# A change to a kernel

A Trainium2 kernel in Tile. Each change is traced through the code before it is run; then its result is given, and at the end why.

## The inputs

From the reference program:

~~~python
D_MODEL = 1024
BATCH = 1
SEQ = 256
DEPTH = 2
HEAD_DIM = 64
A_Q_HEADS = 8
A_KV_HEADS = 2
WINDOW = 128
B_HEADS = 8
WIN_ROWS = 8
WIN_COLS = 16
QCOLS = 16
KCOLS = QCOLS + WIN_COLS
C_Q_HEADS = 8
C_KV_HEADS = 2
A_Q = A_Q_HEADS * HEAD_DIM
A_KV = A_KV_HEADS * HEAD_DIM
B_W = B_HEADS * HEAD_DIM
C_Q = C_Q_HEADS * HEAD_DIM
C_KV = C_KV_HEADS * HEAD_DIM
BRANCH_WIDTH = A_Q
N_BRANCH = 3
IN_SIZES = (A_Q, A_KV, A_KV, B_W, B_W, B_W, C_Q, C_KV, C_KV, N_BRANCH * D_MODEL)
N_IN = A_Q + 2 * A_KV + 3 * B_W + C_Q + 2 * C_KV + N_BRANCH * D_MODEL
D_FF = 2816
META = 16
BLOCK = 128
PAD_FRONT = BLOCK - META
GRID_W = 64
ROPE_THETA = 10000.0
EPS = 1e-6
NEG = -1e30
kernel_name = "hybrid_gated_window_neighbourhood_axial_encoder"
_drawn_inputs = setup_inputs
def setup_inputs(seed: int = 0) -> dict:
    key = jax.random.key(seed)
    ks = jax.random.split(key, 17)
    f32 = jnp.float32
    def nrm(k, shape, scale):
        return jax.random.normal(k, shape, f32) * scale
    def gain(k, shape):
        return 1.0 + 0.02 * jax.random.normal(k, shape, f32)
    return {
        "x": nrm(ks[0], (BATCH, SEQ, D_MODEL), 1.0),
        "meta_tokens": nrm(ks[1], (META, D_MODEL), 1.0),
        "ffn1_norm": gain(ks[2], (DEPTH, D_MODEL)),
        "ffn1_w_in": nrm(ks[3], (DEPTH, D_MODEL, 2 * D_FF), D_MODEL ** -0.5),
        "ffn1_w_out": nrm(ks[4], (DEPTH, D_FF, D_MODEL), D_FF ** -0.5),
        "mix_norm": gain(ks[5], (DEPTH, D_MODEL)),
        "w_in": nrm(ks[6], (DEPTH, D_MODEL, N_IN), D_MODEL ** -0.5),
        "sink_a": nrm(ks[7], (DEPTH, A_Q_HEADS), 0.5),
        "rpb_b": nrm(ks[8], (DEPTH, B_HEADS, 2 * WIN_ROWS - 1, 2 * WIN_COLS - 1), 0.1),
        "qnorm_c": gain(ks[9], (DEPTH, HEAD_DIM)),
        "knorm_c": gain(ks[10], (DEPTH, HEAD_DIM)),
        "w_branch": nrm(ks[11], (DEPTH, N_BRANCH, BRANCH_WIDTH, D_MODEL), BRANCH_WIDTH ** -0.5),
        "w_out": nrm(ks[12], (DEPTH, D_MODEL, D_MODEL), D_MODEL ** -0.5),
        "ffn2_norm": gain(ks[13], (DEPTH, D_MODEL)),
        "ffn2_w_in": nrm(ks[14], (DEPTH, D_MODEL, 2 * D_FF), D_MODEL ** -0.5),
        "ffn2_w_out": nrm(ks[15], (DEPTH, D_FF, D_MODEL), D_FF ** -0.5),
        "final_norm": gain(ks[16], (D_MODEL,)),
    }
def setup_inputs(seed=0):
    import zlib
    import numpy as np
    out = dict(_drawn_inputs(seed))
    spreads = {}
    factors = {'ffn1_norm': 4.481,
     'mix_norm': 8.0,
     'sink_a': 8.0,
     'rpb_b': 4.945,
     'qnorm_c': 8.0,
     'knorm_c': 8.0,
     'ffn2_norm': 4.929,
     'final_norm': 2.86}
    for name, (base, spread) in spreads.items():
        noise = np.random.default_rng([zlib.crc32(name.encode()), seed]).standard_normal(out[name].shape)
        drawn = base * np.exp(spread * noise) if base else spread * noise
        out[name] = __import__('jax').numpy.asarray(drawn.astype(out[name].dtype))
    for name, factor in factors.items():
        out[name] = (out[name] * factor).astype(out[name].dtype)
    return out
~~~

## The kernel

This version passes the check below. Parts that the changes do not touch are left out, as marked.

~~~python
import math
from contextlib import ExitStack
import numpy as np
import concourse.bass as bass
import concourse.tile as tile
from concourse import mybir
from concourse._compat import with_exitstack
F32 = mybir.dt.float32
F32R = mybir.dt.float32r
AF = mybir.ActivationFunctionType
ALU = mybir.AluOpType
AX = mybir.AxisListType.X
PSUM = bass.MemoryType.PSUM
D = 1024
DFF = 2816
DEPTH = 2
META = 16
GRID = 256
T = GRID + META
ROWS, COLS = 4, 64
HD = 64
EPS = 1e-6
NEG = -1e30
A_Q, A_KV = 0, 512
B_Q, B_K, B_V = 768, 1280, 1792
C_Q, C_KV = 2304, 2816
GATES = 3072
def _constants():
# ... lines 29 to 35 left out
    def angles(position, freq_index, dim):
        inv = (10000.0 ** (-(np.arange(0, dim, 2) / dim))).astype(np.float32)
        return (position[None, :].astype(np.float32) * inv[freq_index][:, None]).astype(np.float32)
# ... lines 39 to 46 left out
    def window(qpos):
        ok = (np.abs(qpos[:, None] - pos[None, :]) <= 128) | ~grid[None, :]
        return np.where(ok, 0.0, NEG)
    mask_a = [window(pos[i * 128:(i + 1) * 128]) for i in range(2)]
    mask_am = window(np.tile(pos[GRID:], 8))
    mask_b = []
    for i in range(2):
        qc = 32 * i + 31 - p // ROWS
        kc = np.tile(24 * i + np.arange(40), ROWS)
        start = np.clip(qc - 8, 0, COLS - 16)
        ok = (kc[None, :] >= start[:, None]) & (kc[None, :] < start[:, None] + 16)
        mask_b.append(np.concatenate([np.where(ok, 0.0, NEG), np.zeros((128, META))], axis=1))
# ... lines 59 to 71 left out
def encoder_kernel(ctx: ExitStack, tc: tile.TileContext, x, meta_tokens, ffn1_norm, ffn1_w_in, ffn1_w_out,
# ... lines 73 to 75 left out
    PE, ACT, DVE, POOL = nc.tensor, nc.scalar, nc.vector, nc.gpsimd
    _, where = _constants()
    NCONST = consts.shape[1]
    RAW, SPLIT, PTS = 4, 4, 4
    const = ctx.enter_context(tc.tile_pool(name="const", bufs=1))
    big = ctx.enter_context(tc.tile_pool(name="big", bufs=1))
    wts = ctx.enter_context(tc.tile_pool(name="wts", bufs=2))
    sb = ctx.enter_context(tc.tile_pool(name="sb", bufs=2))
    ps = ctx.enter_context(tc.tile_pool(name="ps", bufs=1, space=PSUM))
    counter = [0]
    def nm(s):
        counter[0] += 1
        return f"{s}{counter[0]}"
    def scr():
        return sb.tile([128, 2, T], F32, name=nm("scr"), tag="scr", bufs=5)
    def acc_tile():
        return ps.tile([128, 2, 512], F32, name=nm("acc"), tag="acc", bufs=2)
    def bank(tag, bufs=1):
        return ps.tile([128, 512], F32, name=nm(tag), tag=tag, bufs=bufs)
    def bc(ap, n):
        return ap[:, None, :].to_broadcast([ap.shape[0], n, ap.shape[1]])
    flip_copy = [0]
    def late_dma(dst, src):
        tc.keep_in_program_order(nc.sync.dma_start(dst, src))
    def evac(dst, src):
        flip_copy[0] ^= 1
        if flip_copy[0]:
            ACT.copy(dst, src)
        else:
            DVE.tensor_copy(dst, src)
    cst = const.tile([128, NCONST], F32, name="cst")
    n_id = where["ident"][1]
    ACT.dma_start(cst[:, :n_id], consts[:, :n_id])
    def C(name):
        a, b = where[name]
        return cst[:, a:b]
    ident, heads = C("ident"), C("heads")
    ones = const.tile([128, 128], F32, name="ones")
    POOL.memset(ones, 1.0)
    h = big.tile([128, 8, T], F32, name="h")
    def wide():
        return sb.tile([128, 4, T], F32, name=nm("p"), tag="p", bufs=3)
    def qk(*shape, dt=F32):
        n = math.prod(shape)
        t = sb.tile([128, 1408], dt, name=nm("qk"), tag="qk", bufs=6)[:, :n]
        names = " ".join("abcd"[:len(shape)])
        return t.rearrange(f"p ({names}) -> p {names}", **dict(zip("abcd", shape)))
    norm1 = sb.tile([128, 128], F32, name="norm1", tag="dg", bufs=2)[:16]
    ACT.dma_start(norm1, ffn1_norm.rearrange("l (k p) -> (l k) p", p=128))
    pt = bank("s", 3)
    for _ in range(10):
# ... lines 127 to 130 left out
    for half in range(2):
# ... lines 132 to 135 left out
    gcol = const.tile([128, 60], F32, name="gcol")
# ... lines 137 to 142 left out
    def load_pair(j):
        pt = bank("s", 3)
        for i in range(2):
            for k in range(2):
                c0 = (2 * j + k) * 128
                PE.transpose(pt[:, (2 * i + k) * 128:(2 * i + k + 1) * 128], x_nat[i][:, c0:c0 + 128], ident)
        hv = h[:, 2 * j:2 * j + 2, :GRID].rearrange("p k (c r) -> p k r c", r=ROWS)
        pv = pt.rearrange("p (i k r c) -> p i k r c", i=2, k=2, r=2)
        ACT.copy(hv[:, :, 0:2, :], pv[:, 0])
        DVE.tensor_copy(hv[:, :, 2:4, :], pv[:, 1])
    gshuf = const.tile([128, 4], F32, name="gshuf")
    swap16 = [(i + 16) % 32 for i in range(32)]
    sink = const.tile([128, DEPTH, 8], F32, name="sink")
    in_mixer = [False]
    unit_no = [0]
    def lo_engine():
        unit_no[0] += 1
        return POOL if in_mixer[0] and unit_no[0] % 3 == 0 else DVE
    def unit(nk, loads, pairs=False):
        n = nk * 256
        raw = wts.tile([128, 1024], F32, name=nm("raw"), tag="raw", bufs=RAW)
        hi = wts.tile([128, 1024], F32R, name=nm("hi"), tag="hi", bufs=SPLIT)
        lo = wts.tile([128, 1024], F32R, name=nm("lo"), tag="lo", bufs=SPLIT)
        for dst, src in loads:
# ... lines 167 to 178 left out
    def plain(w, r0, nk, c0):
        units = []
        while nk:
            n = min(nk, 4)
            units.append(unit(n, [(lambda t, n=n: t.rearrange("p (k c) -> p k c", k=n),
                                   w[r0:r0 + n * 128, c0:c0 + 256].rearrange("(k p) c -> p k c", p=128))]))
            r0 += n * 128
            nk -= n
        return units
    def head_pairs(w, c0, half):
        units = []
        for r0 in (0, 512):
            loads = []
            for g in range(2):
                src = w[r0:r0 + 512, c0 + g * 256 + half * 128:c0 + g * 256 + half * 128 + 128]
                loads.append((lambda t, g=g: t.rearrange("p (k g c) -> p k g c", k=4, g=2)[:, :, g, :],
                              src.rearrange("(k p) c -> p k c", p=128)))
            units.append(unit(4, loads, pairs=True))
        return units
    def branch_rows(w, c0, paired):
        if not paired:
            return plain(w, 0, 4, c0)
        src = w[:, c0:c0 + 256].rearrange("(g t p) c -> g p t c", g=2, t=4)
        return [unit(4, [(lambda t, g=g: t[g * HD:(g + 1) * HD].rearrange("p (k c) -> p k c", k=4), src[g])
                         for g in range(2)])]
    def mm(acc, units, xh, xl, xk, n):
        rows = [(hi, lo, kk) for hi, lo in units for kk in range(hi.shape[1])]
        for k, (hi, lo, kk) in enumerate(rows):
            if isinstance(xh, list):
                rh, rl = xh[k // 4][:, k % 4, :n], xl[k // 4][:, k % 4, :n]
            else:
                rh, rl = xh[:, xk + k, :n], xl[:, xk + k, :n]
            for m in range(2):
                o = acc[:, m, :n]
                a, b = hi[:, kk, m * 128:(m + 1) * 128], lo[:, kk, m * 128:(m + 1) * 128]
                PE.matmul(o, a, rh, start=k == 0, stop=False)
                PE.matmul(o, a, rl, start=False, stop=False)
                PE.matmul(o, b, rh, start=False, stop=k == len(rows) - 1)
    def residual(mp, units, xh, xl, n, nxt):
        a = acc_tile()
        mm(a, units, xh, xl, 0, n)
        hv = h[:, 2 * mp:2 * mp + 2, :n]
        DVE.scalar_tensor_tensor(hv, a[:, :, :n], 0.5, hv, op0=ALU.mult, op1=ALU.add)
        if nxt is not None:
            nxt.pair(mp, n)
    def split(hi, lo, src):
        ACT.copy(hi, src)
        DVE.tensor_tensor(lo, src, hi.bitcast(F32), op=ALU.subtract)
    def rsqrt(dst, v, tmp):
        ACT.activation(dst, v, AF.Sqrt)
        DVE.reciprocal(dst, dst)
        DVE.tensor_tensor(tmp, dst, dst, op=ALU.mult)
        DVE.tensor_tensor(tmp, tmp, v, op=ALU.mult)
        DVE.tensor_scalar(tmp, tmp, -0.5, 1.5, op0=ALU.mult, op1=ALU.add)
        DVE.tensor_tensor(dst, dst, tmp, op=ALU.mult)
    class Norm:
        def __init__(self, g0):
            self.g0 = g0
            self.xh = big.tile([128, 8, T], F32R, name=nm("xh"), tag="xh")
            self.xl = big.tile([128, 8, T], F32R, name=nm("xl"), tag="xl")
            self.ss = big.tile([128, 2, T], F32, name=nm("ss"), tag="ss")
# ... lines 240 to 253 left out
        def finish(self, n):
            pt = bank("s", 3)
            for i in range(2):
                PE.matmul(pt[:, :n], ones, self.ss[:, i, :n], start=i == 0, stop=i == 1)
            r = big.tile([128, T], F32, name=nm("rstd"), tag="rstd", bufs=1)
            t = scr()
            DVE.tensor_scalar(t[:, 0, :n], pt[:, :n], 1.0 / D, EPS, op0=ALU.mult, op1=ALU.add)
            rsqrt(r[:, :n], t[:, 0, :n], t[:, 1, :n])
            return r
    def other_gains():
        grows = sb.tile([128, 128], F32, name="grows", tag="dg", bufs=2)[:44]
        for i, g in enumerate((mix_norm, ffn2_norm)):
            late_dma(grows[16 * i:16 * i + 16], g.rearrange("l (k p) -> (l k) p", p=128))
        late_dma(grows[32:40], final_norm.rearrange("(k p) -> k p", p=128))
        for i, g in enumerate((qnorm_c, knorm_c)):
            late_dma(grows[40 + 2 * i:42 + 2 * i].rearrange("l (r d) -> l r d", r=2),
                     g[:, None, :].to_broadcast([DEPTH, 2, HD]))
        pt = bank("pv")
        PE.transpose(pt[:, :44], grows, ident[:44, :44])
        DVE.tensor_copy(gcol[:, 16:], pt[:, :44])
        DVE.stream_shuffle(gshuf, gcol[:, 56:60], swap16)
    def ffn(w1, w2, norm, nxt, n, first=None):
        r = rb = None
        for half, (k0, nk) in enumerate(((0, 12), (12, 10))):
            hh = big.tile([128, 12, T], F32R, name=nm("hh"), tag="hh")
            hl = big.tile([128, 12, T], F32R, name=nm("hl"), tag="hl")
            for j in range(nk // 2):
# ... lines 281 to 286 left out
                mm(ua, plain(w1, 0, 8, DFF + (k0 + 2 * j) * 128), norm.xh, norm.xl, 0, n)
                g = scr()[:, :, :n]
                gate, up = ga[:, :, :n], ua[:, :, :n]
                if half == 0 and j == 0:
                    u = scr()[:, :, :n]
                    ACT.copy(g, gate)
                    ACT.copy(u, up)
                    gate, up = g, u
                DVE.tensor_tensor(g, gate, rb, op=ALU.mult)
# ... lines 296 to 298 left out
                split(hh[:, 2 * j:2 * j + 2, :n], hl[:, 2 * j:2 * j + 2, :n], g)
            if first and not half:
                other_gains()
            for mp in range(4):
                residual(mp, plain(w2, k0 * 128, nk, mp * 256), hh, hl, n, nxt if half else None)
    def small(shape=(128, 8)):
        return sb.tile(list(shape), F32, name=nm("sm"), tag="sm", bufs=14)
    def scores(p, i, s, den, mx, add, start, scale):
        n = s.shape[1]
        if scale is None:
            DVE.tensor_tensor_reduce(p[:, i, :n], s, add, -0.125, start, op0=ALU.add, op1=ALU.min,
                                     accum_out=mx[:, i:i + 1])
            ACT.activation(p[:, i, :n], p[:, i, :n], AF.Exp, bias=mx[:, i:i + 1], scale=-1.0,
                           accum_out=den[:, i:i + 1])
        else:
            DVE.tensor_reduce(mx[:, i:i + 1], s, axis=AX, op=ALU.max)
            DVE.tensor_scalar(mx[:, i:i + 1], mx[:, i:i + 1], scale, -1.0, op0=ALU.mult, op1=ALU.mult)
            ACT.activation(p[:, i, :n], s, AF.Exp, bias=mx[:, i:i + 1], scale=scale, accum_out=den[:, i:i + 1])
    def add_sinks(den, mx, sinks, n):
        e = small()
        DVE.tensor_tensor(e[:, :n], sinks, mx[:, :n], op=ALU.add)
        ACT.activation(e[:, :n], e[:, :n], AF.Exp)
        DVE.tensor_tensor(den[:, :n], den[:, :n], e[:, :n], op=ALU.add)
    def normalise(p, den):
        n = p.shape[1]
        DVE.reciprocal(den[:, :n], den[:, :n])
        DVE.tensor_tensor(p, p, den[:, :n, None].to_broadcast([128, n, p.shape[2]]), op=ALU.mult)
    def backwards(ap, blocks):
        return bass.AP(tensor=ap.tensor, offset=ap.offset + 127, ap=[list(ap.ap[0]), [128, blocks], [-1, 128]])
    def weighted(pv, vm, pmt, both, of_tile):
        for t in range(4 if vm is not None else 0):
            PE.matmul(pv[:, t * 128:(t + 1) * 128], vm[:, t * 128:(t + 1) * 128], pmt, start=t == 0, stop=False)
        for t, pts in enumerate(both):
            for kt in range(2):
                for g in range(2):
                    a, b = of_tile(t, g, kt, pts)
                    PE.matmul(pv[g * HD:(g + 1) * HD, t * 128:(t + 1) * 128], a, b,
                              start=vm is None and kt == 0, stop=kt == 1 and (vm is None or t == 3))
    def spread_meta(dst, src):
        DVE.tensor_tensor(dst, src, C("head_of")[:, :, None].to_broadcast([128, 8, HD]), op=ALU.mult)
    def v_prep(vt, meta_queries):
        vrep = sb.tile([128, 8, META], F32, name=nm("vrep"), tag="vrep", bufs=1)
        DVE.tensor_copy(vrep, vt[:, None, GRID:].to_broadcast([128, 8, META]))
        pt = bank("s", 3)
        for i in range(2):
            PE.transpose(pt[:, i * 128:(i + 1) * 128], vt[:, i * 128:(i + 1) * 128], ident)
        PE.transpose(pt[:, 256:384], vrep.rearrange("p a b -> p (a b)"), ident)
        v01 = sb.tile([128, 2, 128], F32, name=nm("v01"), tag="v01", bufs=2)
        DVE.tensor_copy(v01, pt[:, :256].rearrange("p (a b) -> p a b", a=2))
        vm = sb.tile([128, 8, HD], F32, name=nm("vm"), tag="vm", bufs=2)
        vv = pt[:, 256:384].rearrange("p (g d) -> p g d", g=2)
        for t in range(4):
            DVE.tensor_tensor(vm[:, 2 * t:2 * t + 2, :], vv,
                              C("head_of")[:, 2 * t:2 * t + 2, None].to_broadcast([128, 2, HD]), op=ALU.mult)
        v16 = None
        if meta_queries:
            PE.transpose(pt[:META, 384:512], vt[:, GRID:], ident)
            v16 = sb.tile([META, 128], F32, name=nm("v16"), tag="v16", bufs=1)
            DVE.tensor_copy(v16, pt[:META, 384:512])
        return v01, vm.rearrange("p h d -> p (h d)"), v16
    def grouped(br, q, kk, vt, oh, ol, masks, mask_m, sinks, sink_m, rq, meta_queries):
        v01, vm, v16 = v_prep(vt, meta_queries)
        if rq is None:
            nsink = small()
            DVE.tensor_scalar(nsink, sinks, -1.0, None, op0=ALU.mult)
        def products(qi, half, pm):
            p, mx, den = wide(), small(), small()
            for i in range(4):
                t, g = 2 * half + i // 2, i % 2
                s = bank("s", 3)[:, :T]
                PE.matmul(s, q[g * HD:(g + 1) * HD, t, qi * 128:(qi + 1) * 128], kk[g * HD:(g + 1) * HD, :],
                          start=True, stop=True)
                if rq is None:
                    scores(p, i, s, den, mx, masks[qi], nsink[:, 4 * g + t:4 * g + t + 1], None)
                else:
                    c = qi * 8 + 2 * t + g
                    scores(p, i, s, den, mx, None, None, rq[:, c:c + 1])
            if rq is None:
                e = small()
                DVE.tensor_copy(e[:, :4].rearrange("p (t g) -> p t g", g=2),
                                sinks.rearrange("p (g t) -> p t g", g=2)[:, 2 * half:2 * half + 2, :])
                add_sinks(den, mx, e[:, :4], 4)
            normalise(p[:, :, :GRID], den)
            DVE.tensor_tensor(pm[:, 4 * half:4 * half + 4], p[:, :, GRID:],
                              den[:, :4, None].to_broadcast([128, 4, META]), op=ALU.mult)
            return p
        def turned(p):
            both = []
            for t2 in range(2):
                pt = bank("s", 3)
                for g in range(2):
                    for kt in range(2):
                        PE.transpose(pt[:, (2 * g + kt) * 128:(2 * g + kt + 1) * 128],
                                     p[:, 2 * t2 + g, kt * 128:(kt + 1) * 128], ident)
                pts = sb.tile([128, 512], F32, name=nm("pts"), tag="pts", bufs=PTS)
                ACT.copy(pts, pt)
                both.append(pts)
            return both
        def values(qi, pm, both):
            pmt = sb.tile([128, 128], F32, name=nm("pmt"), tag="pmt", bufs=2)
            pt = bank("s", 3)
            PE.transpose(pt[:, :128], pm.rearrange("p a b -> p (a b)"), ident)
            DVE.tensor_copy(pmt, pt[:, :128])
            pv = bank("pv")
            weighted(pv, vm, pmt, both, lambda t, g, kt, pts: (
                v01[:, kt, g * HD:(g + 1) * HD], pts[:, (2 * g + kt) * 128:(2 * g + kt + 1) * 128]))
            sl = (slice(None), slice(4 * br, 4 * br + 4), slice(qi * 128, (qi + 1) * 128))
            split(oh[sl], ol[sl], pv.rearrange("p (t q) -> p t q", t=4))
        def meta_products():
            qm = sb.tile([128, 4, META], F32, name=nm("qm"), tag="qm", bufs=1)
            DVE.tensor_copy(qm, q[:, :, GRID:])
            qm = qm.rearrange("p t j -> p (t j)")
            s = bank("s", 3)[:, :T]
            for g in range(2):
                PE.matmul(s[g * HD:(g + 1) * HD, :], qm[g * HD:(g + 1) * HD, :], kk[g * HD:(g + 1) * HD, :],
                          start=True, stop=True)
            p = sb.tile([128, 1, T], F32, name=nm("pq"), tag="pq", bufs=1)
            den, mx = small(), small()
            nsm = None
            if rq is None:
                nsm = small()[:, :1]
                DVE.tensor_scalar(nsm, sink_m, -1.0, None, op0=ALU.mult)
            scores(p, 0, s, den, mx, mask_m, nsm, None if rq is None else rq[:, 16:17])
            if rq is None:
                add_sinks(den, mx, sink_m, 1)
            normalise(p[:, 0:1, :], den)
            return p
        last = None
        for qi in range(2):
            pm = sb.tile([128, 8, META], F32, name=nm("pm"), tag="pm", bufs=2)
            done = []
            for half in range(2):
                p = products(qi, half, pm)
                if last is not None:
                    last()
                yield
                last = lambda p=p, qi=qi, half=half, pm=pm, done=done: (
                    done.extend(turned(p)), values(qi, pm, done) if half else None)
        if meta_queries:
            p = meta_products()
        last()
        if not meta_queries:
            return
        yield
        pt = bank("s", 3)
        for kt in range(2):
            PE.transpose(pt[:, kt * 128:(kt + 1) * 128], p[:, 0, kt * 128:(kt + 1) * 128], ident)
        PE.transpose(pt[:META, 256:384], p[:, 0, GRID:], ident)
        pts = sb.tile([128, 512], F32, name=nm("pts"), tag="pts", bufs=PTS)
        evac(pts[:, :256], pt[:, :256])
        evac(pts[:META, 256:384], pt[:META, 256:384])
        pv = bank("pv")
        for g in range(2):
            o = pv[g * HD:(g + 1) * HD, :HD]
            for kt in range(2):
                PE.matmul(o, v01[:, kt, g * HD:(g + 1) * HD], pts[:, kt * 128 + g * HD:kt * 128 + (g + 1) * HD],
                          start=kt == 0, stop=False)
            PE.matmul(o, v16[:, g * HD:(g + 1) * HD], pts[:META, 256 + g * HD:256 + (g + 1) * HD],
                      start=False, stop=True)
        sl = (slice(None), slice(4 * br, 4 * br + 4), slice(GRID, T))
        split(oh[sl], ol[sl], pv[:, :4 * META].rearrange("p (t j) -> p t j", t=4))
    KB, KH = 176, 88
    def bias_load(l, qi):
        raw = qk(8, KB)
        POOL.memset(raw[:, :, 160:], 0.0)
        for a in range(4):
            for kr in range(4):
                off = l * 8 * 465 + (kr + a + 4) * 31 - (16 if qi == 0 else 24)
                src = bass.AP(tensor=rpb_b.tensor, offset=rpb_b.offset + off, ap=[[1, 32], [465, 8], [1, 40]])
                nc.sync.dma_start(raw[a::4, :, kr * 40:(kr + 1) * 40], src)
        DVE.scalar_tensor_tensor(raw, raw, 8.0, bc(C(f"mask_b{qi}"), 8), op0=ALU.mult, op1=ALU.add)
        return raw
    def neighbourhood(biases, q, kb, vb, oh, ol, meta_queries):
        vk = []
        for qi in range(2):
            for kt in range(2):
                pt = bank("s", 3)
                for t in range(4):
                    PE.transpose(pt[:KH, t * 128:(t + 1) * 128], vb[:, t, qi, kt * KH:(kt + 1) * KH], ident)
                a = sb.tile([KH, 512], F32, name=nm("vk"), tag="vk", bufs=4)
                evac(a, pt[:KH, :])
                vk.append(a)
        if meta_queries:
            vrep = sb.tile([128, 4, 8, META], F32, name=nm("vrb"), tag="pts", bufs=PTS)
            DVE.tensor_copy(vrep, vb[:, :, 0, None, 160:].to_broadcast([128, 4, 8, META]))
            pt = bank("s", 3)
            for t in range(4):
                PE.transpose(pt[:, t * 128:(t + 1) * 128], vrep[:, t].rearrange("p a b -> p (a b)"), ident)
            vm = sb.tile([128, 8, HD], F32, name=nm("vm"), tag="vm", bufs=2)
# ... lines 488 to 490 left out
            pm = sb.tile([128, 8, META], F32, name=nm("pm"), tag="pm", bufs=2)[:META]
            for g in range(2):
                s = bank("s", 3)
                for t in range(4):
                    PE.matmul(s[:META, t * META:(t + 1) * META], q[g * HD:(g + 1) * HD, t, GRID:],
                              kb[g * HD:(g + 1) * HD, t, 0, 160:], start=True, stop=True)
                sv = s[:META, :4 * META].rearrange("p (t j) -> p t j", t=4)
                DVE.tensor_reduce(mx[:META, 4 * g:4 * g + 4], sv, axis=AX, op=ALU.max)
                DVE.tensor_tensor(pm.rearrange("p (t g) j -> p t g j", g=2)[:, :, g, :], sv,
                                  mx[:META, 4 * g:4 * g + 4, None].to_broadcast([META, 4, META]), op=ALU.subtract)
            ACT.activation(pm, pm, AF.Exp, scale=0.125)
            DVE.tensor_reduce(den[:META], pm, axis=AX, op=ALU.add)
# ... lines 503 to 506 left out
            pmt = sb.tile([128, 128], F32, name=nm("pmt"), tag="pmt", bufs=2)
            DVE.tensor_copy(pmt[:, :META], pt[:, :META])
            pv = bank("pv")
            for t in range(4):
                PE.matmul(pv[:, t * META:(t + 1) * META], vm[:, t * 128:(t + 1) * 128], pmt[:, :META],
                          start=True, stop=True)
            sl = (slice(None), slice(4, 8), slice(GRID, T))
            split(oh[sl], ol[sl], pv[:, :4 * META].rearrange("p (t j) -> p t j", t=4))
        def products(qi, half):
            p, mx, den = wide(), small(), small()
            for i in range(4):
                t, g = 2 * half + i // 2, i % 2
                s = bank("s", 3)[:, :KB]
                PE.matmul(s, q[g * HD:(g + 1) * HD, t, qi * 128:(qi + 1) * 128],
                          kb[g * HD:(g + 1) * HD, t, qi, :], start=True, stop=True)
                scores(p, i, s, den, mx, biases[qi][:, 2 * t + g, :], 3.0e38, None)
            normalise(p[:, :, :KB], den)
            return p
        def turned(p):
            both = []
            for t2 in range(2):
                pt = bank("s", 3)
                for g in range(2):
                    for kt in range(2):
                        PE.transpose(pt[:KH, (2 * g + kt) * 128:(2 * g + kt + 1) * 128],
                                     p[:, 2 * t2 + g, kt * KH:(kt + 1) * KH], ident)
                pts = sb.tile([128, 512], F32, name=nm("pts"), tag="pts", bufs=PTS)
                ACT.copy(pts[:KH].rearrange("p (b q) -> p b q", b=4), backwards(pt[:KH], 4))
                both.append(pts)
            return both
        def values(qi, both):
            pv = bank("pv")
            weighted(pv, None, None, both, lambda t, g, kt, pts: (
                vk[2 * qi + kt][:, (2 * t + g) * HD:(2 * t + g + 1) * HD],
                pts[:KH, (2 * g + kt) * 128:(2 * g + kt + 1) * 128]))
            sl = (slice(None), slice(4, 8), slice(qi * 128, (qi + 1) * 128))
            split(oh[sl], ol[sl], pv.rearrange("p (t q) -> p t q", t=4))
        last = None
        for qi in range(2):
            done = []
            for half in range(2):
                p = products(qi, half)
                if last is not None:
                    last()
                yield
                last = lambda p=p, qi=qi, half=half, done=done: (
                    done.extend(turned(p)), values(qi, done) if half else None)
        last()
    def mixer(l, norm, nxt, last):
        w = w_in[l]
        n_out = GRID if last else T
        if l == 0:
            late_dma(cst[:, n_id:], consts[:, n_id:])
            late_dma(sink, sink_a.partition_broadcast(128))
        biases = [bias_load(l, qi) for qi in range(2)]
        r = norm.finish(T)
        rb = bc(r, 2)
        xh, xl = norm.xh, norm.xl
        oh = big.tile([128, 12, T], F32R, name=nm("oh"), tag="hh")
        ol = big.tile([128, 12, T], F32R, name=nm("ol"), tag="hl")
        def proj(wt, n=T):
            a = acc_tile()
            mm(a, wt, xh, xl, 0, n)
            return a
        def q_tile():
            return qk(4, T)
        def kv_tile(tag):
            return sb.tile([128, T], F32, name=nm(tag), tag=tag, bufs=2)
        vb, kb = qk(4, 2, KB), qk(4, 2, KB)
        qb = q_tile()
        for dst, c0 in ((vb, B_V), (kb, B_K)):
            for half in range(2):
                a = proj(plain(w, 0, 8, c0 + half * 256))
                for qi in range(2):
                    t0 = qi * 96
                    for m in range(2):
                        DVE.tensor_tensor(
                            dst[:, 2 * half + m, qi, :160].rearrange("p (r c) -> p r c", r=4),
                            a[:, m, t0:t0 + 160].rearrange("p (c r) -> p r c", r=4),
                            r[:, t0:t0 + 160].rearrange("p (c r) -> p r c", r=4), op=ALU.mult)
                    DVE.tensor_tensor(dst[:, 2 * half:2 * half + 2, qi, 160:], a[:, :, GRID:T],
                                      bc(r[:, GRID:], 2), op=ALU.mult)
        for half in range(2):
            a = proj(plain(w, 0, 8, B_Q + half * 256), n_out)
            for qi in range(2):
                o = qb[:, 2 * half:2 * half + 2, qi * 128:(qi + 1) * 128]
                back = bass.AP(tensor=o.tensor, offset=o.offset + 127, ap=[list(o.ap[0]), list(o.ap[1]), [-1, 128]])
                DVE.tensor_tensor(back, a[:, :, qi * 128:(qi + 1) * 128], bc(r[:, qi * 128:(qi + 1) * 128], 2),
                                  op=ALU.mult)
            if not last:
                DVE.tensor_tensor(qb[:, 2 * half:2 * half + 2, GRID:], a[:, :, GRID:T], bc(r[:, GRID:], 2),
                                  op=ALU.mult)
        tab = None
        def rope_a(dst, src, m):
            n = src.shape[2]
            t = scr()[:, :m, :n]
            for qd in range(4):
                s0, d0 = 32 * qd, 32 * (qd ^ 1)
                DVE.tensor_tensor(t[d0:d0 + 32], src[s0:s0 + 32], bc(tab[s0:s0 + 32, 1, :n], m), op=ALU.mult)
            DVE.tensor_tensor(dst, src, bc(tab[:, 0, :n], m), op=ALU.mult)
            POOL.tensor_tensor(dst, dst, t, op=ALU.add)
        ka, va = kv_tile("k"), kv_tile("v")
        qa, qc = [None], [None]
        def a_keys():
            nonlocal tab
            tab = scr()
            DVE.tensor_tensor(tab[:, 0, :], C("cos_a"), r, op=ALU.mult)
            DVE.tensor_tensor(tab[:, 1, :], C("sin_a"), r, op=ALU.mult)
            a = proj(plain(w, 0, 8, A_KV))
            rope_a(ka[:, None, :], a[:, 0:1, :T], 1)
            DVE.tensor_tensor(va, a[:, 1, :T], r, op=ALU.mult)
        def a_queries(half):
            if not half:
                qa[0] = q_tile()
            a = proj(head_pairs(w, A_Q, half), n_out)
            rope_a(qa[0][:, 2 * half:2 * half + 2, :n_out], a[:, :, :n_out], 2)
        def mix_a():
            sink_m = None
            if not last:
                t8 = small()
                DVE.tensor_tensor(t8, sink[:, l, :], C("head_of"), op=ALU.mult)
                sink_m = sb.tile([128, 8], F32, name=nm("sinkm"), tag="sinkm", bufs=1)[:, :1]
                DVE.tensor_reduce(sink_m, t8, axis=AX, op=ALU.add)
            return grouped(0, qa[0], ka, va, oh, ol, (C("mask_a0"), C("mask_a1")), C("mask_am"), sink[:, l, :],
                           sink_m, None, not last)
        rq, rqv, t24 = (sb.tile([128, 24], F32, name=nm(x), tag=x, bufs=1) for x in ("rq", "rqv", "t24"))
        sqm = sb.tile([128, 4, META], F32, name=nm("sqm"), tag="sqm", bufs=1)
        kc, vc = kv_tile("k"), kv_tile("v")
        def rope_c(dst, u, col, m):
            n = u.shape[2]
            t = scr()[:, :m, :n]
            tb = scr()
            DVE.tensor_scalar(tb[:, 0, :], C("cos_c"), gcol[:, 56 + col:57 + col], None, op0=ALU.mult)
            DVE.tensor_scalar(tb[:, 1, :], C("sin_c"), gshuf[:, col:col + 1], None, op0=ALU.mult)
            DVE.stream_shuffle(t, u, swap16)
            POOL.tensor_tensor(dst, u, bc(tb[:, 0, :n], m), op=ALU.mult)
            DVE.tensor_tensor(t, t, bc(tb[:, 1, :n], m), op=ALU.mult)
            DVE.tensor_tensor(dst, dst, t, op=ALU.add)
        def c_keys():
            a = proj(plain(w, 0, 8, C_KV))
            u = scr()
            DVE.tensor_tensor(u[:, 0, :], a[:, 0, :T], r, op=ALU.mult)
            DVE.tensor_tensor(vc, a[:, 1, :T], r, op=ALU.mult)
            ACT.activation(u[:, 1, :], u[:, 0, :], AF.Square)
            for i in range(2):
                PE.matmul(a[:, i, T:T + 136], heads, u[:, 1, i * 136:(i + 1) * 136], start=True, stop=True)
            v2 = scr()
            rk = scr()
            DVE.tensor_scalar(v2[:, 0, :].rearrange("p (a b) -> p a b", a=2), a[:, :, T:T + 136], 1.0 / HD, EPS,
                              op0=ALU.mult, op1=ALU.add)
            rsqrt(rk[:, 0, :], v2[:, 0, :], v2[:, 1, :])
            rope_c(kc[:, None, :], u[:, 0:1, :], 2 + l, 1)
            DVE.tensor_tensor(kc, kc, rk[:, 0, :], op=ALU.mult)
        def c_queries(half):
            if not half:
                qc[0] = q_tile()
            a = proj(head_pairs(w, C_Q, half), n_out)
            u, sq = scr()[:, :, :n_out], scr()[:, :, :n_out]
            DVE.tensor_tensor(u, a[:, :, :n_out], rb[:, :, :n_out], op=ALU.mult)
            ACT.activation(sq, u, AF.Square)
            for i in range(2):
                for qi in range(2):
                    c0 = T + qi * 4 + i * 2
                    PE.matmul(a[:, 0, c0:c0 + 2], sq[:, i, qi * 128:(qi + 1) * 128], heads[:, ::HD],
                              start=True, stop=True)
            DVE.tensor_copy(rqv[:, :16].rearrange("p (q h c) -> p q h c", q=2, h=2)[:, :, half, :],
                            a[:, 0, T:T + 8].rearrange("p (q c) -> p q c", q=2))
            if not last:
                DVE.tensor_copy(sqm[:, 2 * half:2 * half + 2, :], sq[:, :, GRID:])
                if half:
                    for g in range(2):
                        rows = slice(g * HD, (g + 1) * HD)
                        PE.matmul(a[rows, 1, T:T + 1], sqm[rows].rearrange("p t j -> p (t j)"), ones[rows, :1],
                                  start=True, stop=True)
                    DVE.tensor_copy(rqv[:, 16:17], a[:, 1, T:T + 1])
            rope_c(qc[0][:, 2 * half:2 * half + 2, :n_out], u, l, 2)
            if half:
                nq = 16 if last else 17
                DVE.tensor_scalar(rqv[:, :nq], rqv[:, :nq], 1.0 / HD, EPS, op0=ALU.mult, op1=ALU.add)
                rsqrt(rq[:, :nq], rqv[:, :nq], t24[:, :nq])
                DVE.tensor_scalar(rq[:, :nq], rq[:, :nq], 0.125, None, op0=ALU.mult)
        def mix_c():
            return grouped(2, qc[0], kc, vc, oh, ol, None, None, None, None, rq, not last)
        tot, halves = [], []
        def gated(b, mp):
            if not tot:
                tot.extend(qk(4, T) for _ in range(2))
            if b == 2 and not halves:
                halves.extend([qk(4, T, dt=F32R) for _ in range(2)] for _ in range(2))
            g = sb.tile([128, 2, T], F32, name=nm("gate"), tag="gate", bufs=2)[:, :, :n_out]
            a = proj(plain(w, 0, 8, GATES + b * D + mp * 256), n_out)
            DVE.tensor_tensor(g, a[:, :, :n_out], rb[:, :, :n_out], op=ALU.mult)
            ACT.activation(g, g, AF.Tanh, scale=0.5)
            a = acc_tile()
            mm(a, branch_rows(w_branch[l, b], mp * 256, b != 1), oh, ol, 4 * b, n_out)
            i, j = divmod(2 * mp, 4)
            tt = tot[i][:, j:j + 2, :n_out]
            DVE.scalar_tensor_tensor(tt if b == 1 else g, g, 1.0, a[:, :, :n_out], op0=ALU.add, op1=ALU.mult)
            if b == 0:
                POOL.tensor_tensor(tt, tt, g, op=ALU.add)
            elif b == 2:
                DVE.tensor_tensor(tt, tt, g, op=ALU.add)
                split(halves[0][i][:, j:j + 2, :n_out], halves[1][i][:, j:j + 2, :n_out], tt)
        def weave(attention, others):
            for _ in attention:
                if others:
                    others.pop(0)()
        others = [a_keys, lambda: a_queries(0), lambda: a_queries(1), c_keys]
        weave(neighbourhood(biases, qb, kb, vb, oh, ol, not last), others)
        others += [lambda: c_queries(0), lambda: c_queries(1)]
        others += [lambda mp=mp: gated(1, mp) for mp in range(4)]
        weave(mix_a(), others)
        others += [lambda mp=mp: gated(0, mp) for mp in range(4)]
        weave(mix_c(), others)
        others += [lambda mp=mp: gated(2, mp) for mp in range(4)]
        for work in others:
            work()
        mh, ml = halves
        for mp in range(4):
            residual(mp, plain(w_out[l], 0, 8, mp * 256), mh, ml, n_out, nxt)
    class Final:
        def __init__(self):
            self.ss = big.tile([128, 2, T], F32, name=nm("ss"), tag="ss")
            self.y = [wide().rearrange("p k t -> p (k t)")[:, :D] for _ in range(2)]
        def pair(self, j, n):
            self.sq = scr() if j else self.ss
            ACT.activation(self.sq[:, :, :n], h[:, 2 * j:2 * j + 2, :n], AF.Square)
            if j in (1, 2):
                POOL.tensor_tensor(self.ss[:, :, :n], self.ss[:, :, :n], self.sq[:, :, :n], op=ALU.add)
            for k in (2 * j, 2 * j + 1):
                ACT.activation(h[:, k, :n], h[:, k, :n], AF.Copy, scale=gcol[:, 48 + k:49 + k])
            if j % 2:
                self.half(j // 2)
        def half(self, j):
            self.pt = []
            for qi in range(2):
                pt = bank("s", 3)
                for k in range(4):
                    PE.transpose(pt[:, k * 128:(k + 1) * 128], h[:, 4 * j + k, qi * 128:(qi + 1) * 128], ident)
                self.pt.append(pt)
                if j == 0:
                    evac(self.y[qi][:, :512], pt)
        def finish(self):
            dst = out[0].rearrange("(r q c) d -> q c r d", r=ROWS, q=2)
            st = bank("s", 3)
            for qi in range(2):
                for i in range(4):
                    PE.matmul(st[:, qi:qi + 1], (self.ss, self.sq)[i // 2][:, i % 2, qi * 128:(qi + 1) * 128],
                              ones[:, :1], start=i == 0, stop=i == 3)
            v, r, t = small(), small(), small()
            DVE.tensor_scalar(v[:, :2], st[:, :2], 1.0 / D, EPS, op0=ALU.mult, op1=ALU.add)
            rsqrt(r[:, :2], v[:, :2], t[:, :2])
            for qi in range(2):
                rc = r[:, qi:qi + 1]
                DVE.tensor_scalar(self.y[qi][:, :512], self.y[qi][:, :512], rc, None, op0=ALU.mult)
                ACT.activation(self.y[qi][:, 512:], self.pt[qi], AF.Copy, scale=rc)
                (nc.sync if qi == 0 else ACT).dma_start(dst[qi], self.y[qi])
    norm = Norm(0)
    load_pair(0)
# ... lines 766 to 770 left out
    for l in range(DEPTH):
        last = l == DEPTH - 1
        nxt = Norm(16 + 8 * l)
        ffn(ffn1_w_in[l], ffn1_w_out[l], norm, nxt, T, first if l == 0 else None)
        norm, nxt = nxt, Norm(32 + 8 * l)
        in_mixer[0] = True
        mixer(l, norm, nxt, last)
        in_mixer[0] = False
        norm, nxt = nxt, (Final() if last else Norm(8))
        ffn(ffn2_w_in[l], ffn2_w_out[l], norm, nxt, GRID if last else T)
        norm = nxt
    norm.finish()
_INS = ['x', 'meta_tokens', 'ffn1_norm', 'ffn1_w_in', 'ffn1_w_out', 'mix_norm', 'w_in', 'sink_a', 'rpb_b',
        'qnorm_c', 'knorm_c', 'w_branch', 'w_out', 'ffn2_norm', 'ffn2_w_in', 'ffn2_w_out', 'final_norm']
_OUTS = [((1, 256, 1024), 'float32')]
def kernel(**inputs):
# ... lines 787 to 792 left out
    for name, a in given.items():
        arrays[f"in_{name}_dram"] = a
        args.append(nc.dram_tensor(f"in_{name}_dram", a.shape, mybir.dt.from_np(a.dtype), kind="ExternalInput").ap())
    for i, (shape, dtype) in enumerate(_OUTS):
        dt = mybir.dt.from_np(np.dtype(dtype))
        args.append(nc.dram_tensor(f"out_{i}_dram", shape, dt, kind="ExternalOutput").ap())
# ... lines 799 to 804 left out
~~~

## The check

Each version is built for the chip and then run in the instruction-level simulator with its race detector on. The run must end, and the outputs must be finite and agree with the reference within bounds. A version can fail by a data race, a semaphore race, a deadlock, NaN or inf, wrong values, a read of memory that it has not written, or a refusal by the build. The simulator fills memory that was never written with NaN and refuses most reads of bytes that still belong to an earlier tile. Tile gives a tile its slot at its first write; tiles of one tag take their slots in the order in which the code first writes them, while other ready work may be reordered; a deadlock over slots is found when the kernel is built.

## Change 1, to the kernel above

~~~diff
--- before.py
+++ after.py
@@ -336,6 +336,22 @@
                               start=vm is None and kt == 0, stop=kt == 1 and (vm is None or t == 3))
     def spread_meta(dst, src):
         DVE.tensor_tensor(dst, src, C("head_of")[:, :, None].to_broadcast([128, 8, HD]), op=ALU.mult)
+    def stack_q(qs, src):
+        n = src.shape[2]
+        for g in range(2):
+            own, other = slice(g * HD, (g + 1) * HD), slice((1 - g) * HD, (2 - g) * HD)
+            dst = qs[:, g, :, :n]
+            ACT.copy(dst[own], src[own])
+            DVE.tensor_tensor(dst[other], src[own], dst[own].bitcast(F32), op=ALU.subtract)
+    def stack_k(src):
+        ks = qk(4, T, dt=F32R)
+        for g in range(2):
+            own, other = slice(g * HD, (g + 1) * HD), slice((1 - g) * HD, (2 - g) * HD)
+            for rows in (own, other):
+                ACT.copy(ks[rows, g, :], src[own])
+            for rows in (own, other):
+                DVE.tensor_tensor(ks[rows, 2 + g, :], src[own], ks[own, g, :].bitcast(F32), op=ALU.subtract)
+        return ks
     def v_prep(vt, meta_queries):
         vrep = sb.tile([128, 8, META], F32, name=nm("vrep"), tag="vrep", bufs=1)
         DVE.tensor_copy(vrep, vt[:, None, GRID:].to_broadcast([128, 8, META]))
@@ -366,8 +382,9 @@
             for i in range(4):
                 t, g = 2 * half + i // 2, i % 2
                 s = bank("s", 3)[:, :T]
-                PE.matmul(s, q[g * HD:(g + 1) * HD, t, qi * 128:(qi + 1) * 128], kk[g * HD:(g + 1) * HD, :],
-                          start=True, stop=True)
+                for part in range(2):
+                    PE.matmul(s, q[half][:, g, i // 2, qi * 128:(qi + 1) * 128], kk[:, 2 * part + g, :],
+                              start=part == 0, stop=part == 1)
                 if rq is None:
                     scores(p, i, s, den, mx, masks[qi], nsink[:, 4 * g + t:4 * g + t + 1], None)
                 else:
@@ -405,13 +422,17 @@
             sl = (slice(None), slice(4 * br, 4 * br + 4), slice(qi * 128, (qi + 1) * 128))
             split(oh[sl], ol[sl], pv.rearrange("p (t q) -> p t q", t=4))
         def meta_products():
-            qm = sb.tile([128, 4, META], F32, name=nm("qm"), tag="qm", bufs=1)
-            DVE.tensor_copy(qm, q[:, :, GRID:])
-            qm = qm.rearrange("p t j -> p (t j)")
+            qm = sb.tile([128, 2, 2, HD], F32R, name=nm("qm"), tag="qm", bufs=1)
+            POOL.memset(qm.bitcast(F32), 0.0)
+            for g in range(2):
+                for half in range(2):
+                    DVE.tensor_copy(qm[:, g, g, half * 32:half * 32 + 32].rearrange("p (t j) -> p t j", t=2),
+                                    q[half][:, g, :, GRID:])
             s = bank("s", 3)[:, :T]
             for g in range(2):
-                PE.matmul(s[g * HD:(g + 1) * HD, :], qm[g * HD:(g + 1) * HD, :], kk[g * HD:(g + 1) * HD, :],
-                          start=True, stop=True)
+                for part in range(2):
+                    PE.matmul(s, qm[:, g].rearrange("p a b -> p (a b)"), kk[:, 2 * part + g, :],
+                              start=g + part == 0, stop=g + part == 2)
             p = sb.tile([128, 1, T], F32, name=nm("pq"), tag="pq", bufs=1)
             den, mx = small(), small()
             nsm = None
@@ -475,7 +496,7 @@
                 pt = bank("s", 3)
                 for t in range(4):
                     PE.transpose(pt[:KH, t * 128:(t + 1) * 128], vb[:, t, qi, kt * KH:(kt + 1) * KH], ident)
-                a = sb.tile([KH, 512], F32, name=nm("vk"), tag="vk", bufs=4)
+                a = sb.tile([128, 2 * T], F32, name=nm("vk"), tag="vk", bufs=4)[:KH, :512]
                 evac(a, pt[:KH, :])
                 vk.append(a)
         if meta_queries:
@@ -605,21 +626,24 @@
                 DVE.tensor_tensor(t[d0:d0 + 32], src[s0:s0 + 32], bc(tab[s0:s0 + 32, 1, :n], m), op=ALU.mult)
             DVE.tensor_tensor(dst, src, bc(tab[:, 0, :n], m), op=ALU.mult)
             POOL.tensor_tensor(dst, dst, t, op=ALU.add)
-        ka, va = kv_tile("k"), kv_tile("v")
-        qa, qc = [None], [None]
+        va = kv_tile("v")
+        ka, kc, qa, qc = [], [], [], []
         def a_keys():
             nonlocal tab
             tab = scr()
             DVE.tensor_tensor(tab[:, 0, :], C("cos_a"), r, op=ALU.mult)
             DVE.tensor_tensor(tab[:, 1, :], C("sin_a"), r, op=ALU.mult)
             a = proj(plain(w, 0, 8, A_KV))
-            rope_a(ka[:, None, :], a[:, 0:1, :T], 1)
+            kf = scr()
+            rope_a(kf[:, 0:1, :], a[:, 0:1, :T], 1)
             DVE.tensor_tensor(va, a[:, 1, :T], r, op=ALU.mult)
+            ka.append(stack_k(kf[:, 0, :]))
         def a_queries(half):
-            if not half:
-                qa[0] = q_tile()
             a = proj(head_pairs(w, A_Q, half), n_out)
-            rope_a(qa[0][:, 2 * half:2 * half + 2, :n_out], a[:, :, :n_out], 2)
+            qf = scr()[:, :, :n_out]
+            rope_a(qf, a[:, :, :n_out], 2)
+            qa.append(qk(2, 2, T, dt=F32R))
+            stack_q(qa[half], qf)
         def mix_a():
             sink_m = None
             if not last:
@@ -627,11 +651,11 @@
                 DVE.tensor_tensor(t8, sink[:, l, :], C("head_of"), op=ALU.mult)
                 sink_m = sb.tile([128, 8], F32, name=nm("sinkm"), tag="sinkm", bufs=1)[:, :1]
                 DVE.tensor_reduce(sink_m, t8, axis=AX, op=ALU.add)
-            return grouped(0, qa[0], ka, va, oh, ol, (C("mask_a0"), C("mask_a1")), C("mask_am"), sink[:, l, :],
+            return grouped(0, qa, ka[0], va, oh, ol, (C("mask_a0"), C("mask_a1")), C("mask_am"), sink[:, l, :],
                            sink_m, None, not last)
         rq, rqv, t24 = (sb.tile([128, 24], F32, name=nm(x), tag=x, bufs=1) for x in ("rq", "rqv", "t24"))
         sqm = sb.tile([128, 4, META], F32, name=nm("sqm"), tag="sqm", bufs=1)
-        kc, vc = kv_tile("k"), kv_tile("v")
+        vc = kv_tile("v")
         def rope_c(dst, u, col, m):
             n = u.shape[2]
             t = scr()[:, :m, :n]
@@ -655,11 +679,11 @@
             DVE.tensor_scalar(v2[:, 0, :].rearrange("p (a b) -> p a b", a=2), a[:, :, T:T + 136], 1.0 / HD, EPS,
                               op0=ALU.mult, op1=ALU.add)
             rsqrt(rk[:, 0, :], v2[:, 0, :], v2[:, 1, :])
-            rope_c(kc[:, None, :], u[:, 0:1, :], 2 + l, 1)
-            DVE.tensor_tensor(kc, kc, rk[:, 0, :], op=ALU.mult)
+            kf = scr()
+            rope_c(kf[:, 0:1, :], u[:, 0:1, :], 2 + l, 1)
+            DVE.tensor_tensor(kf[:, 0, :], kf[:, 0, :], rk[:, 0, :], op=ALU.mult)
+            kc.append(stack_k(kf[:, 0, :]))
         def c_queries(half):
-            if not half:
-                qc[0] = q_tile()
             a = proj(head_pairs(w, C_Q, half), n_out)
             u, sq = scr()[:, :, :n_out], scr()[:, :, :n_out]
             DVE.tensor_tensor(u, a[:, :, :n_out], rb[:, :, :n_out], op=ALU.mult)
@@ -679,18 +703,22 @@
                         PE.matmul(a[rows, 1, T:T + 1], sqm[rows].rearrange("p t j -> p (t j)"), ones[rows, :1],
                                   start=True, stop=True)
                     DVE.tensor_copy(rqv[:, 16:17], a[:, 1, T:T + 1])
-            rope_c(qc[0][:, 2 * half:2 * half + 2, :n_out], u, l, 2)
+            qf = scr()[:, :, :n_out]
+            rope_c(qf, u, l, 2)
+            qc.append(qk(2, 2, T, dt=F32R))
+            stack_q(qc[half], qf)
             if half:
                 nq = 16 if last else 17
                 DVE.tensor_scalar(rqv[:, :nq], rqv[:, :nq], 1.0 / HD, EPS, op0=ALU.mult, op1=ALU.add)
                 rsqrt(rq[:, :nq], rqv[:, :nq], t24[:, :nq])
                 DVE.tensor_scalar(rq[:, :nq], rq[:, :nq], 0.125, None, op0=ALU.mult)
         def mix_c():
-            return grouped(2, qc[0], kc, vc, oh, ol, None, None, None, None, rq, not last)
+            return grouped(2, qc, kc[0], vc, oh, ol, None, None, None, None, rq, not last)
         tot, halves = [], []
         def gated(b, mp):
-            if not tot:
-                tot.extend(qk(4, T) for _ in range(2))
+            if b == 1:
+                tot.append(sb.tile([128, 2 * T], F32, name=nm("tot"), tag="vk", bufs=4).rearrange(
+                    "p (m t) -> p m t", m=2))
             if b == 2 and not halves:
                 halves.extend([qk(4, T, dt=F32R) for _ in range(2)] for _ in range(2))
             g = sb.tile([128, 2, T], F32, name=nm("gate"), tag="gate", bufs=2)[:, :, :n_out]
@@ -700,7 +728,7 @@
             a = acc_tile()
             mm(a, branch_rows(w_branch[l, b], mp * 256, b != 1), oh, ol, 4 * b, n_out)
             i, j = divmod(2 * mp, 4)
-            tt = tot[i][:, j:j + 2, :n_out]
+            tt = tot[mp][:, :, :n_out]
             DVE.scalar_tensor_tensor(tt if b == 1 else g, g, 1.0, a[:, :, :n_out], op0=ALU.add, op1=ALU.mult)
             if b == 0:
                 POOL.tensor_tensor(tt, tt, g, op=ALU.add)
@@ -711,7 +739,7 @@
             for _ in attention:
                 if others:
                     others.pop(0)()
-        others = [a_keys, lambda: a_queries(0), lambda: a_queries(1), c_keys]
+        others = [a_keys, c_keys, lambda: a_queries(0), lambda: a_queries(1)]
         weave(neighbourhood(biases, qb, kb, vb, oh, ol, not last), others)
         others += [lambda: c_queries(0), lambda: c_queries(1)]
         others += [lambda mp=mp: gated(1, mp) for mp in range(4)]
~~~

### Trace

1. Hunks in order.
 - New `stack_q`, `stack_k`: F32R operands with high and low parts stacked over the two 64-partition halves. `stack_k` takes one "qk" slot (bufs=6).
 - `products` in `grouped`: one 64-row fp32 matmul becomes two 128-row F32R matmuls into one "s" bank.
 - `meta_products`: `qm` becomes [128,2,2,64] F32R, zeroed by POOL, with four accumulating matmuls.
 - `vk` becomes a [128, 544] tile sliced to [:KH, :512].
 - `ka` and `kc` become lists; `qa` and `qc`, already lists, now get one tile per half. `a_keys`, `a_queries`, `c_keys`, `c_queries` each gain a `scr()` tile (`kf` or `qf`, tag "scr", bufs=5). Tag "k" goes.
 - `tot` becomes four tiles of tag "vk" (bufs=4), indexed `tot[mp]`.
 - `others` is reordered to a_keys, c_keys, a_queries(0), a_queries(1).

2. `stack_q`. For g=0, own=0:64 and other=64:128. `ACT.copy(dst[own], src[own])` writes the high part, and the DVE subtract writes `dst[other]`. Both DVE inputs start at partition 0 (64 for g=1), hence in the same quadrant, so the two-quadrant hazard of VectorE in the Trainium skill does not apply. `src[own]` is [64,2,n] and `dst[own]` is [64,2,n]. Every element that is read later (n = 272, or 256 in the last layer, where columns from GRID on are not read) is written.

3. `stack_k`. Indices 0 and 1 hold the high part of group g on both halves; 2 and 3 hold the low part. `kk[:, 2 * part + g, :]` therefore selects high, then low. The product is (qh+ql)·kh + (qh+ql)·kl, which equals q·k. Both halves are written before the read. The head index is `q[half][:, g, i // 2, ...]` with t = 2*half + i//2, matching the columns that `head_pairs(..., half)` loads. Values are right.

4. `meta_products`. Is the start/stop pairing right? g+part runs 0,1,1,2: start at the first only, stop at the last only. The nonzero columns of `qm[:, g]` are block a=g at half*32 + t*16 + j, so row g*64 + (2*half+t)*16 + j, the old order. The other block is zeroed, so it adds 0 to the other group's rows. The single start covers all 128 rows of the bank. This closes.

5. "qk" slots (6). Order: bias0, bias1, vb, kb, qb, ka-stack, kc-stack, qa0, qa1, qc0, qc1. The kc-stack is the seventh; vb is finished after the transposes and `vrep` at the head of `neighbourhood`. At qa0 the live ones are bias1, kb, qb, ka, kc, because bias0 ends with products(0,1). At qc1 the six are ka, kc, qa0, qa1, qc0, qc1, which fits. The four halves come in `gated(2, ...)`, after both attentions. No stall here.

6. "vk" slots (4). Four `vk` tiles are last read in `values` of `neighbourhood`; `tot` is first written by `gated(1, 0)`, issued during `mix_a`, after them. The four tots die with the fourth `gated(2, mp)`, before the next layer's `vk`. `tot[mp]` exists since b=1 is issued first for each mp. This closes too.

7. "scr" slots. `return sb.tile([128, 2, T], F32, name=nm("scr"), tag="scr", bufs=5)` gives five. Does the new order keep more alive? `tab = scr()` is first written in `a_keys` and is read by `rope_a` (`bc(tab[s0:s0 + 32, 1, :n], m)`), called from `a_keys`, `a_queries(0)` and `a_queries(1)`. Before the change these three ran consecutively and `c_keys` came after the last reader. Now `c_keys` stands between, so `tab` stays held through all of it.

8. `a_keys` by first writes: tab, then t, then kf in `rope_a`. t is released after the POOL add, and kf after `stack_k`'s last subtract. Neither needs a later scr tile, so both free up, leaving only tab.

9. `c_keys` by first writes, with tab in slot 0:
 - u (`DVE.tensor_tensor(u[:, 0, :], ...)`): held 2.
 - v2: held 3.
 - rk, through `rsqrt(rk[:, 0, :], v2[:, 0, :], v2[:, 1, :])`: held 4. v2 is finished when rsqrt ends.
 - In `rope_c`, tb is written first: `DVE.tensor_scalar(tb[:, 0, :], ...)`: held 5, or 4 once v2 goes.
 - t: `DVE.stream_shuffle(t, u, swap16)`, taking the slot v2 leaves: tab, u, rk, tb, t, so held 5.
 - kf: `POOL.tensor_tensor(dst, u, bc(tb[:, 0, :n], m), op=ALU.mult)` is its first write, and wants a sixth slot.

10. Can any of the five go before kf is written?
 - u is an input of that very POOL instruction.
 - tb is an input of it as well.
 - t is read by `DVE.tensor_tensor(dst, dst, t, op=ALU.add)`, which needs dst = kf.
 - rk is read by `DVE.tensor_tensor(kf[:, 0, :], kf[:, 0, :], rk[:, 0, :], ...)`, which needs kf.
 - tab waits for `rope_a` in `a_queries(0)` and `(1)`. Those write new scr tiles t and qf, which come after kf in the tag's order of first writes, so they cannot take a slot before kf.
 
 Nothing releases. Could reordering of ready work help? Delaying rk or tb is ruled out: tiles of one tag are first written in code order, so rk, tb, t all precede kf.

11. Cross-check against the passing code: there the destination of `rope_c` in `c_keys` was `kc` from `kv_tile("k")`, not scr, and tab was dead. The live set was u, rk, tb, t plus at most v2, five at most. The count agrees with bufs=5. The change adds two, kf and a live tab, while v2 gives back one: six.

12. Remaining place: `c_queries` holds u, qf, tb, t, with sq released after its matmuls and copy; tab is dead by then. That is at most five. Parts of `unit` and `grouped` left out touch other tags in the printed lines; an unseen scr user could only add to the count, not free these.

13. Weighing: the arithmetic of the stacked operands, the meta matmuls, "qk" and "vk" closes. The "scr" tag needs six tiles at once from five slots in `c_keys` of the first layer, on every schedule. The cycle is kf waiting on u, rk, tb, t and tab, all of which wait on kf. Slot deadlocks are found when the kernel is built, so the forecast is that the build stops with a deadlock before any value is computed.

Verdict before the run: it deadlocks (chance of passing: 4 in 100).

### Result

The version deadlocked.

~~~text
DeadlockException: Deadlock detected!
Tile qm690_4764 (needed by I-4765, InstMemset from kernel.py::426) is waiting for a slot of tag 'qm' of pool 'sb' (bufs=1); all of that tag's slots are held by qm561_3988.
Tile scr396_3079 (needed by I-3085, InstTensorTensor from kernel.py::666) is waiting for a slot of tag 'scr' of pool 'sb' (bufs=5); all of that tag's slots are held by scr364_2886, scr393_3064, scr395_3071, scr397_3080, scr398_3081.
Tile hi525_3751 (needed by I-3754, InstTensorCopy from kernel.py::176) is waiting for a slot of tag 'hi' of pool 'wts' (bufs=4); all of that tag's slots are held by hi467_3436, hi470_3445, hi493_3573, hi496_3582.
Tile acc472_3453 (needed by I-3454, InstMatmult from kernel.py::214) is waiting for a slot of tag 'acc' of pool 'ps' (bufs=2); all of that tag's slots are held by acc418_3170, acc439_3285.
Tile raw553_3899 (needed by I-3902, InstDMACopy from kernel.py::167) is waiting for a slot of tag 'raw' of pool 'wts' (bufs=4); all of that tag's slots are held by raw524_3750, raw527_3756, raw532_3814, raw550_3893.
If the tiles on a line above must be live at the same time, raise bufs= for their tag or give some of them another tag.
  line 827, in kernel: with tile.TileContext(nc) as tc:
~~~

## Trying a fix

Steps 9 and 10: waiting scr396 is `kf`; holders scr364, scr393, scr395, scr397 and scr398 are `tab`, `u`, `rk`, `t`, `tb`. The message's other lines follow from it. The reordered `others` keeps `tab` alive; restoring that line alone frees the sixth slot.

~~~diff
--- before.py
+++ after.py
@@ -740,5 +740,5 @@
                 if others:
                     others.pop(0)()
-        others = [a_keys, c_keys, lambda: a_queries(0), lambda: a_queries(1)]
+        others = [a_keys, lambda: a_queries(0), lambda: a_queries(1), c_keys]
         weave(neighbourhood(biases, qb, kb, vb, oh, ol, not last), others)
         others += [lambda: c_queries(0), lambda: c_queries(1)]
~~~

With `tab` dead before `c_keys`, `kf` takes the slot that `v2` leaves, so "scr" peaks at five. `c_queries` also reaches five. In "qk", `qa[0]` replaces `vb`, `qa[1]` replaces `biases[0]`, and the late key stack takes a slot of `biases[1]`, `kb` or `qb`, all last used before it. The remaining risk is a fault in the F32R operands or their accuracy that the deadlock hid. Chance of passing: 85 in 100.

The patched version passed the check.

The run confirms that the patched version builds and passes the check, though it was not run on a chip. The patch cures the fault for the check and keeps the F32R stacking. It gives up one part of the change, the early place of `c_keys` among the woven pieces. Giving the `kf` of `c_keys` a tag of its own looks like another place to mend, but no run tested it.

## Why change 1 failed

The deciding rule is stated with the check: a tile takes its slot at its first write, and tiles of one tag are first written in code order. Two things protected these lines before the change: `a_keys` and both `a_queries` ran one after another, so `tab` was finished before `c_keys`, and `rope_c` wrote `kc`, a tile of another tag.

On a chip. The build stops while the instructions are being ordered, so no program exists and nothing reaches a chip.

The trace in hindsight. No printed result contradicts the trace. Steps 7 to 11 decided the case, and they hold: the message lists the holders that step 9 counted, with `v2` already gone. The patched version bears out step 7, since it moves `c_keys` behind the last reader of `tab` and changes nothing else. Its pass also agrees with steps 3 and 4 on values, which the failing build had left open. It agrees with step 6 on "vk" as well, but it tests "qk" in the restored order, not in the order that step 5 counted. Step 12 is wrong that parts of `grouped` are left out: `grouped` is printed in full, and the left-out lines are in `unit`, `Norm`, `ffn`, `neighbourhood` and elsewhere. That did not matter to the outcome.

To carry over. When a change reorders woven work or adds a tile to a shared tag, recount the tiles live at each first write in the new code order, including one that a later piece of work still reads across the inserted one, against `bufs` of that tag.
